# A change to a kernel

A Trainium2 kernel in raw Bass. Each change is traced through the code before it is run; then its result is given, and at the end why.

## The inputs

From the reference program:

~~~python
D_MODEL = 2048
BATCH = 1
SEQ = 256
DEPTH = 1
CHUNK = 64
N_META = 16
Q_BLOCK = 128
N_BRANCH = 2
BRANCH_WIDTH = D_MODEL // 2
HD_A = 128
H_A = BRANCH_WIDTH // HD_A
KV_A = H_A // 2
ROT_A = HD_A // 4
H_IDX = D_MODEL // 128
D_IDX = 64
ROT_IDX = D_IDX // 4
TOPK_MAX = 256
DK_B = 128
H_B = BRANCH_WIDTH // DK_B
DV_B = BRANCH_WIDTH // H_B
ROPE_THETA = 500000.0
EPS = 1e-6
SPLIT_SIZES = (H_A * HD_A, KV_A * HD_A, KV_A * HD_A, BRANCH_WIDTH,
               H_IDX * D_IDX, D_IDX, H_IDX,
               H_B * DK_B, H_B * DK_B, H_B * DV_B, BRANCH_WIDTH,
               N_BRANCH * D_MODEL)
N_IN = sum(SPLIT_SIZES)
GRID_W = 64
HEAD_DIM = 128
N_Q_HEADS = 8
N_KV_HEADS = 2
Q_PER_KV = N_Q_HEADS // N_KV_HEADS
ATTN_W = N_Q_HEADS * HEAD_DIM
KV_W = N_KV_HEADS * HEAD_DIM
ROPE_THETA_2 = 10000.0
HYENA_W = D_MODEL - ATTN_W
HYENA_GROUPS = 8
HYENA_ORDER = 2
SHORT_TAPS = 3
FILTER_EMB = 33
FILTER_HIDDEN = 64
DECAY_TARGET = 1e-2
FAST_DECAY_PCT = 0.3
def setup_inputs(seed=0):
    out = dict(first_inputs(seed))
    for name, value in second_inputs(seed + 1).items():
        if name != "x":
            out[name + "_2"] = value
    return out
def setup_inputs(seed=0):
    import zlib
    import numpy as np
    out = dict(_drawn_inputs(seed))
    spreads = {}
    factors = {'hgrn_lb_logits': 8.0,
     'norm_g': 3.246,
     'q_norm_g': 8.0,
     'k_norm_g': 8.0,
     'idx_k_norm_g': 5.973,
     'hgrn_out_norm_g': 17.35,
     'b_gate_2': 64.0,
     'hy_conv_b_2': 52.792,
     'flt_b1_2': 64.0,
     'flt_b2_2': 64.0,
     'flt_b3_2': 64.0,
     'flt_freq_2': 64.0,
     'q_norm_g_2': 37.091,
     'k_norm_g_2': 28.661,
     'mix_norm_g_2': 2.901,
     'flt_w1_2': 8.0,
     'flt_w2_2': 8.0,
     'flt_w3_2': 8.0,
     'flt_w4_2': 8.0,
     'ffn_norm_g_2': 8.0}
    for name, (base, spread) in spreads.items():
        noise = np.random.default_rng([zlib.crc32(name.encode()), seed]).standard_normal(out[name].shape)
        drawn = base * np.exp(spread * noise) if base else spread * noise
        out[name] = __import__('jax').numpy.asarray(drawn.astype(out[name].dtype))
    for name, factor in factors.items():
        out[name] = (out[name] * factor).astype(out[name].dtype)
    return out
~~~

## The kernel

This version passes the check below. Parts that the changes do not touch are left out, as marked.

~~~python
import math
from contextlib import ExitStack
import numpy as np
import concourse.bass as bass
from concourse import mybir
F32 = mybir.dt.float32
F32R = mybir.dt.float32r
I32 = mybir.dt.int32
ALU = mybir.AluOpType
ACT = mybir.ActivationFunctionType
AX_X = mybir.AxisListType.X
P = 128
D = 2048
T = 256
NT = T // P
META = 16
TM = META + T
KEYS = ((0, 72), (72, 72), (144, 128))
KT = D // P
W = 512
EPS = 1e-6
BW = D // 2
BKT = BW // P
HA, KVA, HD = 8, 4, 128
HI, DI = 16, 64
TOPK = 64
CHUNK = 64
ROT_A, ROT_I = HD // 4, DI // 4
THETA_1, THETA_2 = 500000.0, 10000.0
HB = 8
N_FIRST, N_STAGES, N_CONSTS, N_LATER = 2, 19, 7, 5
LEVELS = 7
C_QA, C_KA, C_VA, C_ZA, C_QI, C_KI = 0, 1024, 1536, 2048, 3072, 4096
C_WI, C_QB, C_FB, C_IB, C_ZB, C_GATES = 4160, 4176, 5200, 6224, 7248, 8272
HQ2, HKV2 = 8, 2
U_W = 3 * BW
PROJ2_W = U_W + BW + 2 * HKV2 * HD
FEATS, HID = 33, 64
D_FF = 5632
FKT = D_FF // P
GRID_W = 64
NEG, TAKEN, BIG = -2.0e38, -3.0e38, 1.0e30
ROUND = 12582912.0
PI_1 = 3.140625
PI_2 = float((np.array([math.pi - PI_1], np.float32).view(np.uint32) & np.uint32(0xFFFFF000)).view(np.float32)[0])
PI_3 = float(np.float32(math.pi - PI_1 - PI_2))
def hybrid_layers(nc, a, out):
    ctx = ExitStack()
    with ctx:
        base = 4224
        spot = [base]
        def at(name, shape, dt, offset):
            return nc.alloc_sbuf_tensor_at(name, shape, dt, offset=offset)
        def place(name, shape, dt=F32):
            t = at(name, shape, dt, spot[0])
            spot[0] += -(-4 * int(np.prod(shape[1:])) // 32) * 32
            return t
# ... lines 58 to 66 stand in the diff
        vec_a = place("vec_a", [P, 96])
        vec_b = place("vec_b", [P, 74])
        vec_c = place("vec_c", [P, 37])
        g_q = place("g_q", [P, HD])
        g_k = place("g_k", [P, HD])
        g_i = place("g_i", [P, DI])
        g_o = place("g_o", [P, HD])
        g_q2 = place("g_q2", [P, HD])
# ... lines 75 to 81 stand in the diff
        ones = place("ones", [P, 1])
        ms = place("ms", [P, 16])
        rt = place("rt", [P, 16])
        rs = place("rs", [P, 16])
        nw = place("nw", [P, 16])
        rx = place("rx", [P, 4])
        sm = place("sm", [P, 3, 4])
        lb = place("lb", [P, 3, HB])
        feat_sum = place("feat_sum", [P, P])
        w1_hi = place("w1_hi", [P, FEATS + 1], F32R)
# ... lines 92 to 97 stand in the diff
        rope_q = place("rope_q", [P, NT, 4, ROT_A // 2])
        rope_k = place("rope_k", [P, NT, 4, ROT_A // 2])
# ... lines 100 to 110 stand in the diff
        hf_lo = at("hf_lo", [P, KT - 2, T], F32R, f_at + 18 * KB + LINE)
        assert f_at + 32 * KB + LINE <= x1_at
        hm_hi = at("hm_hi", [P, KT, T], F32R, f_at + 64)
        hm_lo = at("hm_lo", [P, KT, T], F32R, f_at + 64 + 16 * KB)
        y_hi = at("y_hi", [P, 2, BKT, T], F32R, y0 + 64)
        y_lo = at("y_lo", [P, 2, BKT, T], F32R, y0 + 16 * KB + 64)
        kw_raw = at("kw_raw", [P, KT, DI + HI], F32, y0)
        kw_hi = at("kw_hi", [P, KT, DI + HI], F32R, y0 + 5 * KB)
# ... lines 119 to 125 stand in the diff
        stage_a = at("stage_a", [96, P], F32, d0 + 40 * KB)
        stage_b = at("stage_b", [74, P], F32, d0 + 41 * KB)
        stage_c = at("stage_c", [37, P], F32, d0 + 42 * KB)
        z = at("z", [P, NT, D], F32, d0)
        sq = at("sq", [P, W], F32, x1_at + 13 * KB)
        v = at("v", [P, len(KEYS), KVA * HD], F32, d0 + 16 * KB)
        fbt = at("fbt", [P, HB, TM], F32, d0 + 21 * KB + 512)
        ib = at("ib", [P, NT, BW], F32, d0 + 30 * KB)
        ibm = at("ibm", [META, BW], F32, d0 + 38 * KB)
        FM_SLOTS = 3
        ibt = at("ibt", [P, FM_SLOTS, TM], F32, d0 + 42 * KB)
# ... lines 137 to 165 stand in the diff
        hq = at("hq", [P, 4, T], F32, g0 + 3 * 4352)
        ql = at("ql", [P, 4, T], F32, g0 + 3 * 4352 + 4096)
        kl = at("kl", [P, 4, T], F32, g0 + 3 * 4352 + 2 * 4096)
        attn = at("attn", [P, NT, 4, P], F32, g0 + 3 * 4352 + 3 * 4096)
        state = at("state", [P, 4, P], F32, g0 + 3 * 4352 + 4 * 4096)
        klm = at("klm", [P, 4, META], F32, g0 + 3 * 4352 + 4 * 4096 + 2048)
        kd = at("kd", [P, 4, P], F32, d0 + 16 * KB)
        kdm = at("kdm", [META, 4, P], F32, d0 + 18 * KB)
        merged = at("merged", [P, NT, D], F32, d0 + 22 * KB)
        sg = at("sg", [P, 2, NT, W], F32, d0 + 38 * KB)
        sg_early = at("sg_early", [P, 2, 2, NT, W], F32, x1_at)
        mt = at("mt", [P, NT, W], F32, d0 + 46 * KB)
        junk2 = at("junk2", [P, D], F32, h_at)
        x1t_hi0 = at("x1t_hi0", [P, 4, T], F32R, d0 - LINE)
        x1t_lo0 = at("x1t_lo0", [P, 4, T], F32R, d0 + 4 * KB - LINE + 64)
        x1t = at("x1t", [P, 3, 2, 4, T], F32R, d0 + 8 * KB)
        filt = at("filt", [P, 2, 4, W], F32, d0 + 60 * KB)
        f_arg = at("f_arg", [P, P], F32, d0)
        f_n = at("f_n", [P, P], F32, d0 + 512)
        f_m = at("f_m", [P, P], F32, d0 + 1024)
        f_r = at("f_r", [P, P], F32, d0 + 1536)
        f_h = at("f_h", [P, P], F32, d0 + 2048)
        f_w2 = at("f_w2", [P, P], F32, d0 + 2560)
        f_w3 = at("f_w3", [P, P], F32, d0 + 3072)
        f_w4 = at("f_w4", [P, 2 * BW], F32, d0 + 4 * KB)
        decay = at("decay", [P, NT, BW], F32, d0 + 12 * KB)
        taps = at("taps", [P, 2, NT, BW], F32, d0 + 20 * KB)
        absd = at("absd", [P, 2, NT, BW], F32, d0 + 36 * KB)
        t_cos = at("t_cos", [P, 2, P], F32, d0 + 76 * KB)
# ... lines 195 to 201 stand in the diff
        uq = at("uq", [P, 2, NT, W], F32, h_at + 8 * KB)
        zt = at("zt", [P, NT, BW], F32, h_at + 8 * KB)
        sq2 = at("sq2", [P, W], F32, h_at + 16 * KB)
        u = at("u", [P, 2, 2, T], F32, d0 + 32 * KB)
        dgm = at("dgm", [P, T], F32, d0 + 46 * KB)
        onesm = at("onesm", [P, P], F32, d0 + 47 * KB)
        ukv = at("ukv", [P, NT, W], F32, d0 + 40 * KB)
        kt2 = at("kt2", [P, HKV2, T], F32, d0 + 44 * KB)
        p2 = at("p2", [P, 2, 2, T], F32, d0 + 46 * KB)
        pt2 = at("pt2", [P, 2, 2, NT, P], F32, d0 + 50 * KB)
        spec = at("spec", [P, 4, W], F32, d0 + 48 * KB)
# ... lines 213 to 219 stand in the diff
        mt2 = at("mt2", [P, 4, T], F32, h_at + 16 * KB)
        hid = at("hid", [P, FKT, T], F32, d0)
        hid_junk = at("hid_junk", [P, D], F32, d0)
        st_hi = at("st_hi", [P, 2, 4, T], F32R, d0 + 44 * KB + 64)
        st_lo = at("st_lo", [P, 2, 4, T], F32R, d0 + 52 * KB + 64)
        gact = at("gact", [P, 4, T], F32, d0 + 60 * KB + LINE)
        hact = at("hact", [P, 4, T], F32, d0 + 64 * KB + LINE)
        dg2 = at("dg2", [P, T], F32, d0 + 68 * KB + LINE)
        onesq2 = at("onesq2", [P, P], F32, d0 + 70 * KB)
        zf = at("zf", [P, 3, 3, P], F32, x1_at)
        prod = at("prod", [P, 3, P], F32, x1_at + 4608)
        rest = at("rest", [P, 3, P], F32, x1_at + 6144)
        part = at("part", [P, 3, P], F32, x1_at + 7680)
        names = ["total", "shift", "lost", "lost2"]
        gp = {n: at(n, [P, P], F32, x1_at + 9216 + 512 * i) for i, n in enumerate(names)}
        ps = [ctx.enter_context(nc.psum_tensor(f"ps{i}", [P, W], F32)) for i in range(8)]
        def sem(name):
            return ctx.enter_context(nc.semaphore(name))
        consts_in = sem("consts_in")
        later_in = sem("later_in")
        stages_in = sem("stages_in")
        squared = sem("squared")
        rs_ready = sem("rs_ready")
        turn_lo = sem("turn_lo")
        turn_hi = sem("turn_hi")
        turn_done = sem("turn_done")
        kw_stage = sem("kw_stage")
        kw_in = sem("kw_in")
        first_in = sem("first_in")
        x_in = [sem(f"x_in{c}") for c in range(4)]
        meta_in = sem("meta_in")
        meta_stage = sem("meta_stage")
        raw_first = sem("raw_first")
        first_hi = sem("first_hi")
        first_lo = sem("first_lo")
        warm_ready = sem("warm_ready")
        raw_in = [sem(f"raw_in{s}") for s in range(4)]
        split_hi = sem("split_hi")
        split_lo = sem("split_lo")
        half_done = sem("half_done")
        chunk_kept = sem("chunk_kept")
        dg_ready = sem("dg_ready")
        rsb_prod = sem("rsb_prod")
        rsb_kept = sem("rsb_kept")
        fm_kept = sem("fm_kept")
        fm_turned = sem("fm_turned")
# ... lines 266 to 398 left out
        CHUNKS2 = [U_W, U_W + W, U_W + BW] + [W * i for i in U_ORDER]
# ... lines 400 to 430 left out
        H_BANK = [2 + k % 6 for k in range(KT)]
        IDX_AT = QI_AT[1] + 7
        IDX_UNITS = [(0, list(range(e + 6 * u, min(e + 6 * u + 6, HI), 2))) for u in range(3) for e in range(2)] \
            + [(1, [h]) for h in range(HI)]
# ... lines 435 to 455 left out
        assert HG_AT[0] >= ZB_AT + 4 and TOP_AT[1] + 8 < ATT_AT + 2 * HA and HG_END[1] + 10 <= 8 * Q_P1
# ... lines 457 to 517 left out
        def _(sp):
# ... lines 519 to 545 left out
            sp.dma_start(kw_raw[:, :, :], tile_rows(w_in, 0, D, slice(C_KI, C_KI + DI + HI))).then_inc(kw_in, 16)
            def load_halves(q, w, c0):
                for s in range(4):
                    sp.wait_ge(split_lo, 8 * q + 2 * s - 6)
                    sp.dma_start(raw[:, s, :, :].rearrange("p k (e n) -> p (k e) n", e=2),
                                 tile_rows(w, (s % 2) * BW, BW, slice(c0 + (s // 2) * T, c0 + (s // 2) * T + T))
# ... lines 552 to 568 left out
            def load_branches2(j):
                for s in range(4):
# ... lines 571 to 573 left out
                    sp.dma_start(raw[:, s, :, :].rearrange("p k (e n) -> p (k e) n", e=2),
                                 tile_rows(w, 0, BW, slice(c0, c0 + T))).then_inc(raw_in[s], 16)
# ... lines 576 to 590 left out
            with sp.Fori(0, D_FF // W) as j:
                for i, w in enumerate((a["w_ffn_gate_2"][0], a["w_ffn_up_2"][0])):
                    for s in range(4):
                        sp.wait_ge(split_lo, 8 * (Q_FFN + i + 2 * j) + 2 * s - 6)
                        sp.dma_start(raw[:, s, :, :].rearrange("p k (e n) -> p (k e) n", e=2),
                                     tile_rows(w, (s // 2) * BW, BW, bass.ds(j * W + (s % 2) * T, T))
# ... lines 597 to 600 left out
            for s in range(4):
                q = Q_DOWN + FKT // 4 - 1
                sp.wait_ge(split_lo, 8 * q + 2 * s - 6)
                sp.dma_start(raw[:, s, :, :].rearrange("p (k e) n -> p k (e n)", e=2),
                             tile_rows(a["w_ffn_down_2"][0], D_FF - 4 * P + (s % 2) * 2 * P, 2 * P,
                                       slice((s // 2) * BW, (s // 2) * BW + BW))).then_inc(raw_in[s], 16)
# ... lines 607 to 613 left out
        def _(pool):
# ... lines 615 to 635 left out
            const_loads = [
                (rope_a[:, :, :, :], a["c_rope_a"][META:TM].rearrange("(b p) c n -> p b c n", p=P)),
                (rope_am[:, :, :], a["c_rope_a"][0:META]),
                (rope_i[:, 0:NT, :, :], a["c_rope_i"][META:TM].rearrange("(b p) c n -> p b c n", p=P)),
                (rope_i[:, NT, :, :], a["c_rope_i"][0:P]),
                (g_q[:, :], a["q_norm_g"].broadcast_to([P, HD])),
                (g_k[:, :], a["k_norm_g"].broadcast_to([P, HD])),
                (g_i[:, :], a["idx_k_norm_g"].broadcast_to([P, DI])),
# ... lines 644 to 651 left out
            assert len(later_loads) == N_LATER
            assert len(const_loads) == N_CONSTS and len(stage_loads) == N_STAGES
# ... lines 654 to 710 left out
            for table, name in ((t_cos, "c_cos"), (t_sin, "c_sin"), (i_cos, "c_icos"), (i_sin, "c_isin")):
# ... lines 712 to 715 left out
        def _(act):
# ... lines 717 to 738 left out
            def keep_h_hi(k):
                act.wait_ge(h_turned, k + 1)
                act.activation(h_hi[:, k, META:TM], ps[H_BANK[k]][:, 0:T], ACT.Copy, scale=vec_a[:, k:k + 1]
# ... lines 742 to 782 left out
            def keep_chunk(n):
# ... lines 784 to 790 left out
                elif c0 < C_KI:
                    dst = [qi[:, b, c0 - C_QI:c0 - C_QI + W] for b in range(NT)]
                elif c0 < C_FB:
                    dst = [qb[:, b, c0 - C_QB:c0 - C_QB + W] for b in range(NT)]
                elif c0 < C_GATES:
                    dst = [z[:, b, BW + c0 - C_ZB:BW + c0 - C_ZB + W] for b in range(NT)]
# ... lines 797 to 828 left out
            def squares(heads):
                act.wait_ge(rs_ready, n_roots[0])
                for i, (p, src, col) in enumerate(heads):
                    ins = act.activation(sqj[0:p, :], src, ACT.Square, accum_out=ms[0:p, col:col + 1])
# ... lines 833 to 852 left out
            def attention_step(g):
# ... lines 854 to 889 left out
                if r == 0 and 0 <= i < NT * HA:
# ... lines 891 to 894 left out
                    ins = keep_bank(pt[0:72, i % 2, 0:2, :].rearrange("p k n -> p (k n)"), bank, 72)
                    if i >= HA:
                        ins = keep_bank(pt[:, i % 2, 2, :], bank, P, c0=2 * P)
                    ins.then_inc(pt_kept, 1)
                for b in range(NT):
                    if g == ZA_AT + 2 * b:
# ... lines 901 to 904 left out
                        act.activation(silu_a[:, :], z[:, b, 0:BW], ACT.Sigmoid).then_inc(za_sig, 1)
                    if g == ZB_AT + 2 * b:
# ... lines 907 to 910 left out
                        act.activation(silu_a[:, :], z[:, b, BW:D], ACT.Sigmoid).then_inc(zb_sig, 1)
            def hgrn_step(g, half):
# ... lines 913 to 934 left out
                for c in range(NT):
                    if e == 7 + 2 * c:
                        act.wait_ge(hb_kept, 2 * half + c + 1)
                        squares([(P, qb[:, c, (4 * half + i) * HD:(4 * half + i + 1) * HD], 4 * c + i) for i in range(4)])
# ... lines 939 to 943 left out
            def branch_step(g):
                if 2 <= g < KT // 2:
                    for k in (2 * g, 2 * g + 1):
                        keep_h_hi(k)
                if g == META_AT + 2:
                    act.wait_ge(meta_stage, 2)
                    act.activation(h_hi[:, :, 0:META], mg[:, :, :], ACT.Copy).then_inc(meta_stage, 1)
                if g == KW_AT - 2:
                    act.wait_ge(kw_in, 16)
                    act.activation(kw_hi[:, :, :], kw_raw[:, :, :], ACT.Copy).then_inc(kw_stage, 1)
                if g == KW_AT + 3:
                    act.wait_ge(kw_stage, 3)
                    act.activation(kwt[:, :], ps[2][0:DI + HI, 0:TM], ACT.Copy).then_inc(kw_stage, 1)
# ... lines 957 to 969 left out
                if g == KWT_AT + 2:
                    act.wait_ge(kw_stage, 5)
                    for i in range(3):
                        p = META if i == 2 else P
                        ins = act.activation(kiw[0:p, i, :], ps[5][0:p, i * (DI + HI):(i + 1) * (DI + HI)],
# ... lines 975 to 1043 left out
            def attention2_step(g):
# ... lines 1045 to 1064 left out
                if r == 0 and 0 <= i < 8:
                    b, h = i // 4, 2 * (i % 4)
                    act.wait_ge(o_prod, base_i + i + 1)
                    act.activation(ya_hi[:, h:h + 2, b * P:(b + 1) * P],
# ... lines 1069 to 1089 left out
            def hyena_step(g):
# ... lines 1091 to 1109 left out
                if 0 <= w < 4:
                    act.wait_ge(z_turned, 4)
                    for i in (2 * w, 2 * w + 1):
                        act.activation(ut[:, 2 * BKT + i, :], ut[:, 2 * BKT + i, :], ACT.Copy,
                                       scale=vec_a[:, 64 + i:65 + i]).then_inc(z_biased, 1)
                for i in range(4):
                    if g == ZS_AT[i] + 2:
# ... lines 1117 to 1119 left out
                        act.activation(even[:, :], ps[ZS_BANK[i][0]][:, :], ACT.Copy).then_inc(z_even, 1)
# ... lines 1121 to 1189 left out
        def _(dve):
# ... lines 1191 to 1240 left out
            dve.tensor_copy(vec_a[:, 0:KT], ps[1][:, 0:KT]).then_inc(vec_kept, 1)
            dve.wait_ge(vec_kept, 1)
            def keep_h_lo(k):
                dve.wait_ge(h_hi_kept, k + 1)
                dve.scalar_tensor_tensor(h_lo[:, k, META:TM], ps[H_BANK[k]][:, 0:T], vec_a[:, k:k + 1],
                                         h_hi[:, k, META:TM].bitcast(F32), ALU.mult, ALU.subtract).then_inc(h_lo_kept, 1)
# ... lines 1247 to 1280 left out
            qi_h = qi[:, :, :].rearrange("p b (h d) -> p b h d", d=DI)
# ... lines 1282 to 1299 left out
            def norm_step(g):
                if g == KI_AT:
                    dve.wait_ge(kw_stage, 6)
                    head_norm(kiw[:, :, 0:DI], P, NT + 1, DI, g_i)
                if g == KI_AT + 1:
                    half = ROT_I // 2
                    tmp = [sq[:, i * 3 * half:(i + 1) * 3 * half].rearrange("p (g d) -> p g d", d=half)
                           for i in range(4)]
                    rotate(kiw[:, :, 0:half], kiw[:, :, half:2 * half], rope_i[:, :, 0, :], rope_i[:, :, 1, :], tmp)
                if g == KI_AT + 2:
                    for i in range(2):
                        dve.tensor_copy(ki2[:, :, i, :], kiw[:, :, 0:DI])
                    dve.tensor_scalar(wi[:, :, :], kiw[:, 0:NT, DI:DI + HI], HI ** -0.5 * DI ** -0.5, None,
                                      ALU.mult).then_inc(ki_ready, 1)
                    dve.wait_ge(ki_ready, 1)
                if g == KIT_AT + 2:
                    dve.wait_ge(ki_turned, 1)
                    dve.tensor_copy(kit[:, :], ps[2][:, 0:TM]).then_inc(ki_kept, 1)
                for i in range(2):
                    for b in range(NT):
                        if g == QI_AT[i] + b:
                            dve.wait_ge(chunk_kept, kept_by(CHUNK_OF[C_QI + i * W]))
                            rotate_heads(qi_h[:, b, 8 * i:8 * i + 8, :], P, 8, ROT_I // 2, rope_i[:, b],
                                         (qi_ready, NT * i + b + 1))
                    if g == QI_AT[i] + 5:
                        dve.wait_ge(qi_turned, i + 1)
                        for p in range(2):
                            x = 4 * i + 2 * p
                            ins = dve.tensor_copy(qit[:, x:x + 2, :].rearrange("p h t -> p (h t)"), ps[6 + p][:, :])
# ... lines 1329 to 1348 left out
            def select_step(g):
                u = g - IDX_AT - 2
                if 0 <= u < len(IDX_UNITS):
# ... lines 1352 to 1354 left out
                    for x, h in enumerate(heads):
                        src = relu[:, u % 2, x * nk:(x + 1) * nk]
                        added = unit_heads_before(u) + x
                        if added % HI == 0:
                            ins = dve.tensor_scalar(score[:, b, 0:nk], src, wi[:, b, h:h + 1], None, ALU.mult)
                        else:
                            dve.wait_ge(idx_acc, added)
                            ins = dve.scalar_tensor_tensor(score[:, b, 0:nk], src, wi[:, b, h:h + 1],
                                                           score[:, b, 0:nk], ALU.mult, ALU.add)
                        ins.then_inc(idx_acc, 1)
                for b in range(NT):
# ... lines 1366 to 1369 left out
                    if slot == 0:
                        dve.wait_ge(idx_acc, HI * (b + 1))
# ... lines 1372 to 1380 left out
            def softmax_step(g):
# ... lines 1382 to 1404 left out
                for b in range(NT):
                    if g == ZA_AT + 2 * b:
                        dve.wait_ge(za_sig, 2 * b + 1)
                        dve.tensor_tensor(z[:, b, 0:BW], z[:, b, 0:BW], silu_a[:, :], ALU.mult).then_inc(za_sig, 1)
                    if g == OA_AT + b:
                        dve.wait_ge(za_sig, 4)
                        dve.wait_ge(o_kept, NT * HA)
                        dve.tensor_tensor(z[:, b, 0:BW], z[:, b, 0:BW], oa[:, b, :], ALU.mult).then_inc(ya_ready, 1)
                    if g == ZB_AT + 2 * b:
                        dve.wait_ge(zb_sig, 2 * b + 1)
                        dve.tensor_tensor(z[:, b, BW:D], z[:, b, BW:D], silu_a[:, :], ALU.mult).then_inc(zb_sig, 1)
                    if g == ZB_AT + 2 * b + 1:
                        dve.wait_ge(zb_sig, 2 * b + 2)
                        dve.wait_ge(later_in, 16 * N_LATER)
                        zb_h = z[:, b, BW:D].rearrange("p (h d) -> p h d", d=HD)
                        link(dve.tensor_tensor(zb_h, zb_h, g_o[:, :].unsqueeze(1).broadcast_to([P, HB, HD]), ALU.mult))
            def hgrn_step(g, half):
# ... lines 1422 to 1500 left out
                for c in range(NT):
                    if e == 6 + 2 * c:
                        dve.wait_ge(hb_prod, 2 * half + c + 1)
                        dve.tensor_copy(qb[:, c, half * W:half * W + W], ps[6 + c][:, :]).then_inc(hb_kept, 1)
                if e == 9:
                    dve.wait_ge(squared, (3 + half + 1) * NT)
                    rstd(P, 8, HD)
                    for c in range(NT):
                        for i in range(4):
                            cols = slice((h0 + i) * HD, (h0 + i + 1) * HD)
                            zz = z[:, c, BW + (h0 + i) * HD:BW + (h0 + i + 1) * HD]
                            ins = dve.scalar_tensor_tensor(zz, qb[:, c, cols], rs[:, 4 * c + i:4 * c + i + 1], zz,
                                                           ALU.mult, ALU.mult)
                    ins.then_inc(y_ready, 1)
            def branch_step(g):
                if 2 <= g < KT // 2:
                    for k in (2 * g, 2 * g + 1):
                        keep_h_lo(k)
                if g == META_AT + 2:
                    dve.wait_ge(meta_stage, 1)
                    dve.tensor_tensor(mg[:, :, :], ps[2][:, 0:KT * META].rearrange("p (k t) -> p k t", t=META),
                                      vec_a[:, 0:KT].unsqueeze(2).broadcast_to([P, KT, META]),
                                      ALU.mult).then_inc(meta_stage, 1)
                if g == META_AT + 3:
                    dve.wait_ge(meta_stage, 3)
                    dve.tensor_tensor(h_lo[:, :, 0:META], mg[:, :, :], h_hi[:, :, 0:META].bitcast(F32),
                                      ALU.subtract).then_inc(meta_stage, 1)
                if g == KW_AT - 2:
                    dve.wait_ge(kw_stage, 1)
                    dve.tensor_tensor(kw_lo[:, :, :], kw_raw[:, :, :], kw_hi[:, :, :].bitcast(F32),
                                      ALU.subtract).then_inc(kw_stage, 1)
                if g == VEC_AT + 2:
                    for i, (bank, c0, dst, first, n) in enumerate(((6, 0, vec_a, KT, 96), (7, 0, vec_b, 0, 74),
# ... lines 1534 to 1650 left out
            def filter_step(g):
# ... lines 1652 to 1707 left out
                if g == SPEC_AT + 1:
                    dve.wait_ge(f_norm, 1)
                    dve.reciprocal(inv_norm[:, :], ps[2][:, 0:BKT]).then_inc(inv_kept, 1)
# ... lines 1711 to 1761 left out
            def attention2_step(g):
# ... lines 1763 to 1783 left out
                if r == 0 and 0 <= i < 8:
                    b, h = i // 4, 2 * (i % 4)
                    dve.wait_ge(ya_hi_kept, i + 1)
                    dve.tensor_tensor(ya_lo[:, h:h + 2, b * P:(b + 1) * P],
                                      ps[ATT2_BANK[i % 3]][:, 0:2 * P].rearrange("p (h t) -> p h t", t=P),
                                      ya_hi[:, h:h + 2, b * P:(b + 1) * P].bitcast(F32),
# ... lines 1790 to 1806 left out
            def hyena_step(g):
# ... lines 1808 to 1837 left out
                if g == Z_AT:
                    dve.wait_ge(u_conv, 16)
                    dve.tensor_tensor(ut[:, 2 * BKT:, :], ut[:, 2 * BKT:, :], ut[:, BKT:2 * BKT, :],
                                      ALU.mult).then_inc(z_ready, 1)
                for i in range(4):
                    if g == ZX_AT[i]:
# ... lines 1844 to 1846 left out
                        dve.tensor_tensor(zx[:, part, 0, :], even[:, :], odd, ALU.add)
                        a_, b_ = ((odd, even[:, :]), (even[:, :], odd))[1 - part]
# ... lines 1849 to 1876 left out
                for r in range(4):
                    if g == YH_AT[r] + 4:
# ... lines 1879 to 1884 left out
                        for x in range(2):
                            i = 2 * r + x
                            cols = slice(x * T, (x + 1) * T)
                            dve.scalar_tensor_tensor(tmp[:, cols].rearrange("p (n s) -> p s n", s=2),
                                                     ps[6 + r % 2][:, cols].rearrange("p (s n) -> p s n", s=2),
                                                     inv_norm[:, i:i + 1],
                                                     ut[:, 2 * BKT + i, :].rearrange("p (n s) -> p s n", s=2),
# ... lines 1892 to 2030 left out
        def _(pe):
            def product(dst, left, w_h, w_l, first, last):
                hi, lo = left
                pe.matmul(dst, hi, w_h, start=first, stop=False)
                pe.matmul(dst, hi, w_l, start=False, stop=False)
                return pe.matmul(dst, lo, w_h, start=False, stop=last)
# ... lines 2037 to 2067 left out
                                pe.wait_ge(br_half, 16)
                            held = [v for v in range(w) if TURNS[e][v][1] == bank]
                            if held:
                                pe.wait_ge(turn_lo, 8 * e + held[-1] + 1)
                            for x in range(2):
                                for b in range(NT):
                                    c = (2 * w + x) * P
                                    ins = pe.transpose(ps[bank][:, x * T + b * P:x * T + (b + 1) * P],
                                                       src[:, b, c:c + P], ident[:, :])
                            ins.then_inc(turn_done, 1)
            def turned(e, h):
                pe.wait_ge(turn_lo, 8 * e + h + 1)
            def x1_tile(k, i):
                cols = slice(i * P, (i + 1) * P)
                return x1t_row(k, cols)
            def chunk(q, halves, left, dsts, width=W, step=None, new=None, fresh=False):
                n = 2 * len(halves)
                for x, h in enumerate(halves):
                    if new is not None:
                        turned(new, h)
                    if fresh:
                        pe.wait_ge(y_lo_kept, max(h + 1, 2))
                    first_step = isinstance(q, int) and q == 0 and h == 0
                    if isinstance(q, int) and q == 0 and h:
                        pe.wait_ge(h_lo_kept, 2 * h + 2)
                    if first_step:
                        for e in range(2):
                            pe.wait_ge(h_lo_kept, e + 1)
                            pe.wait_ge((first_lo, split_lo)[e], 1)
                            for i, dst in enumerate(dsts):
                                ins = product(dst, left(e, i), w_hi[:, 0, e, 0:width], w_lo[:, 0, e, 0:width],
                                              e == 0, False)
                    else:
                        pe.wait_ge(split_hi, 8 * q + h + 1)
                        for e in range(2):
                            k = 2 * x + e
                            for i, dst in enumerate(dsts):
                                by_high(dst, left(k, i), w_hi[:, h % 4, e, 0:width], k == 0)
                        pe.wait_ge(split_lo, 8 * q + h + 1)
                        for e in range(2):
                            k = 2 * x + e
                            for i, dst in enumerate(dsts):
                                ins = pe.matmul(dst, left(k, i)[0], w_lo[:, h % 4, e, 0:width],
                                                start=False, stop=(k == n - 1))
                    ins.then_inc(half_done, 1)
                    if step is not None:
                        step(8 * q + h)
# ... lines 2115 to 2121 stand in the diff
                    f = 2 * FM.index(q) + half
                    if h % 4 == 0:
                        if q in (CHUNK_OF[C_KA], CHUNK_OF[C_FB]):
                            pe.wait_ge(chunk_kept, kept_by(q - 2 + half))
                        if f >= 2:
                            pe.wait_ge(fm_kept, 2 * f - 2)
                    by_tile(q, h, 4 * (h % 4), h_moving, [ps[3 * half + x][:, 0:TM] for x in range(2)], KT - 1)
                    step(8 * q + h)
                    turn_step(8 * q + h)
            def turn_units(g):
                for n in FM_BACK:
                    c0 = CHUNKS[n][0]
                    for u in range(4):
                        if g == 8 * n + 3 + 4 * (u // 2) + FM_TURN + 2 * (u % 2):
                            t = fm_turn(n, u)
                            pe.wait_ge(fm_kept, fm_unit(n, u) + 1)
                            pe.wait_ge(ki_kept, 1)
                            if t:
                                pe.wait_ge(fm_back, t)
                            if c0 == C_IB and u == 0:
                                pe.wait_ge(o_kept, NT * HA)
                            src = (ibt if c0 >= C_IB else kvt)[:, t % FM_SLOTS, :]
                            if c0 == C_VA:
                                for b, (k, n_k) in enumerate(KEYS):
                                    ins = pe.transpose(ps[2][0:n_k, b * P:(b + 1) * P], src[:, k:k + n_k], ident[:, :])
                                ins.then_inc(fm_turned, 1)
                                continue
                            pe.transpose(ps[2][0:META, 0:P], src[:, 0:META], ident[:, :])
                            for b in range(NT):
                                ins = pe.transpose(ps[2][:, (b + 1) * P:(b + 2) * P],
                                                   src[:, META + b * P:META + (b + 1) * P], ident[:, :])
                            ins.then_inc(fm_turned, 1)
            def h_tile(k, i):
                cols = slice(0, META) if i == 2 else slice(META + i * P, META + (i + 1) * P)
                return h_hi[:, k, cols], h_lo[:, k, cols]
            def merged_tile(k, i):
                cols = slice(i * P, (i + 1) * P)
                return hm_hi[:, k, cols], hm_lo[:, k, cols]
            def warm(n, cols=W):
                for _ in range(n):
                    pe.matmul(ps[0][:, 0:cols], junk[:, 0:P], junk[:, 0:cols], start=True, stop=True)
            def turn_h(k):
                if k % 4 == 0:
                    pe.wait_ge(x_in[k // 4], 16 * NT)
                if k >= 6:
                    pe.wait_ge(h_lo_kept, k - 6 + 1)
# ... lines 2168 to 2174 left out
            pe.transpose(ps[1][:, 0:KT], stage_a[0:KT, :], ident[0:KT, 0:KT]).then_inc(vec_turned, 1)
# ... lines 2176 to 2180 left out
            def attention_step(g):
# ... lines 2182 to 2189 left out
                for x in range(2):
                    if g == QI_AT[x] + 2:
                        pe.wait_ge(qi_ready, NT * x + NT)
                        pe.wait_ge(qi_kept, 1) if x else pe.wait_ge(rsb_kept, 1)
                        for i in range(4):
                            for b in range(NT):
                                c = (i % 2) * T + b * P
                                ins = pe.transpose(ps[6 + i // 2][:, c:c + P],
                                                   qi[:, b, (4 * x + i) * P:(4 * x + i + 1) * P], ident[:, :])
                        ins.then_inc(qi_turned, 1)
                u = g - IDX_AT
                if 0 <= u < len(IDX_UNITS) and u % 2 == 0:
# ... lines 2202 to 2208 left out
                    for x in range(len(heads)):
                        for e in range(2):
                            h = IDX_UNITS[u + e][1][x]
                            rows = slice(e * DI, e * DI + DI)
                            ins = pe.matmul(ps[6 + e][:, x * nk:(x + 1) * nk], qit[rows, h // 2, b * P:(b + 1) * P],
                                            kit[rows, 0:nk], start=True, stop=True)
# ... lines 2215 to 2243 left out
                if r == 0 and 0 <= i < NT * HA:
# ... lines 2245 to 2248 left out
                    for k, (_k0, n_k) in enumerate(KEYS[0:2 + b]):
                        ins = pe.matmul(dst, pt[0:n_k, i % 2, k, :], v[0:n_k, k, cols], start=(k == 0), stop=(k == 1 + b))
# ... lines 2251 to 2270 left out
            def hgrn_step(g, half):
# ... lines 2272 to 2275 left out
                if e == 4:
# ... lines 2277 to 2281 left out
                    for i in range(2):
                        for x in range(2):
                            for b in range(NT):
                                h = h0 + 2 * i + x
                                ins = pe.transpose(ps[6 + i][:, x * T + b * P:x * T + (b + 1) * P],
                                                   qb[:, b, h * HD:(h + 1) * HD], ident[:, :])
# ... lines 2288 to 2325 left out
                    ins.then_inc(st_prod, 1)
                    pe.wait_ge(kd_kept, 2 * half + 2)
                    for i in range(4):
                        ins = pe.matmul(ps[7][:, i * P:(i + 1) * P], kd[:, i, :], ib[:, 0, vals[i]], start=True, stop=True)
                    ins.then_inc(st_prod, 1)
                for c in range(NT):
                    if e == 4 + 2 * c:
                        pe.wait_ge(st_kept, 2 * half + c + 1)
                        for i in range(4):
                            dst = ps[6 + c][:, i * P:(i + 1) * P]
                            pe.matmul(dst, attn[:, c, i, :], ib[:, c, vals[i]], start=True, stop=False)
                            ins = pe.matmul(dst, ql[:, i, c * P:(c + 1) * P], state[:, i, :], start=False, stop=True)
                        ins.then_inc(hb_prod, 1)
            def y_step(g):
                for i, (at_slot, bank) in enumerate(YT):
                    if g == at_slot:
                        if i < 4:
                            pe.wait_ge(ya_ready, NT)
                        else:
                            pe.wait_ge(y_ready, 2)
                        if i in (2, 3):
                            pe.wait_ge(hb_kept, 4)
                        if i in (4, 5):
                            pe.wait_ge(chunk_kept, N_PROJ)
                        if i > 5:
                            pe.wait_ge(y_lo_kept, i - 1)
                        for e in range(2):
                            k = 2 * (i % 4) + e
                            for b in range(NT):
                                c = (i // 4) * BW + k * P
                                ins = pe.transpose(ps[bank][:, e * T + b * P:e * T + (b + 1) * P], z[:, b, c:c + P],
                                                   ident[:, :])
                        ins.then_inc(y_turned, 1)
            def branch_step(g):
                y_step(g)
                if g < KT // 2 - 2:
                    for k in (2 * g + 4, 2 * g + 5):
                        turn_h(k)
                if g == META_AT:
                    pe.wait_ge(meta_in, 16)
                    pe.wait_ge(h_lo_kept, KT - 3)
                    for k in range(KT):
                        ins = pe.transpose(ps[2][:, k * META:(k + 1) * META], xm[:, k * P:(k + 1) * P],
                                           ident[0:META, 0:META])
                    ins.then_inc(meta_stage, 1)
                if g == KW_AT:
# ... lines 2372 to 2379 stand in the diff
                    pe.wait_ge(vec_kept, 4)
                    n = DI + HI
                    for i in range(3):
                        cols = slice(0, META) if i == 2 else slice(META + i * P, META + (i + 1) * P)
                        ins = pe.transpose(ps[5][0:META if i == 2 else P, i * n:(i + 1) * n], kwt[:, cols],
                                           ident[0:n, 0:n])
                    ins.then_inc(kw_stage, 1)
                if g == VEC_AT:
                    pe.wait_ge(stages_in, 16 * N_STAGES)
                    for bank, c0, src, n in ((6, 0, stage_a, 96), (7, 0, stage_b, 74), (7, P, stage_c, 37), (7, 2 * P, stage_g, 32)):
                        pe.transpose(ps[bank][:, c0:c0 + n], src[0:n, :], ident[0:n, 0:n]).then_inc(vec_turned, 1)
                if g == RSB_AT:
                    pe.wait_ge(dg_ready, 1)
                    pe.wait_ge(vec_kept, 4)
                    pe.matmul(ps[7][:, 0:TM], onesq[:, :], dg[:, :], start=True, stop=True).then_inc(rsb_prod, 1)
                attention_step(g)
                turn_units(g)
                for half in range(2):
                    hgrn_step(g, half)
            for n, (c0, width, m) in enumerate(CHUNKS):
                if m:
                    chunk_fm(n, branch_step)
                    continue
                if n - 2 in FM:
                    pe.wait_ge(fm_kept, fm_unit(max(x for x in FM if x < n), 1 + 2 * (n % 2)) + 1)
                elif n >= 2:
                    pe.wait_ge(chunk_kept, kept_by(n - 2))
                bank = 3 * (n % 2)
                chunk(n, range(8), h_tile, [ps[bank + b][:, 0:width] for b in range(NT)], width, branch_step)
            def filter_step(g):
                for i, w in ((1, f_w2), (2, f_w3)):
                    if g == SIN_AT[i - 1] + 1:
                        pe.wait_ge(fw_in, 16 * 4)
                        pe.wait_ge(f_h_ready, i)
                        pe.matmul(ps[3 * i - 3][:, 0:P], w[:, :], f_h[:, :], start=True, stop=True).then_inc(f_prod, 1)
                for c in range(2):
                    if g == TAPS_AT[c]:
                        pe.wait_ge(f_h_ready, 3)
                        pe.wait_ge(late_in, 16 * 4)
                        pe.wait_ge(br_kept, 4)
                        if c:
                            pe.wait_ge(f_banks, 1)
                        for part in range(2):
                            i = 2 * part + c
                            for half in range(2):
                                rows = slice(HID * half, HID * half + HID)
                                pe.matmul(ps[OUT_BANK[2 * half + part]][:, :], f_h[rows, :],
                                          f_w4[rows, i * W:(i + 1) * W], start=True, stop=True).then_inc(f_out, 1)
                if g == SPEC_AT - 1:
# ... lines 2429 to 2431 left out
                    for i in range(BKT):
# ... lines 2433 to 2436 left out
                if r == 0 and 0 <= i < 4:
# ... lines 2438 to 2442 left out
                    for b in range(NT):
                        left = (t_cos, t_sin)[part][:, b, :]
# ... lines 2445 to 2524 left out
            def hyena_step(g):
# ... lines 2526 to 2529 left out
                if 0 <= w < 4:
# ... lines 2531 to 2534 left out
                    for x in range(4):
                        i = 4 * (w % 2) + x
                        src = ut[:, 2 * BKT + i, :].rearrange("p (n s) -> p s n", s=2)[:, b, :]
                        ins = pe.transpose(ps[ZT_BANK[w]][:, x * P:(x + 1) * P], src, ident[:, :])
                    ins.then_inc(z_turned, 1)
                for i in range(4):
                    if g == ZS_AT[i]:
# ... lines 2542 to 2545 left out
                        for b in range(NT):
                            ins = pe.matmul(ps[ZS_BANK[i][b]][:, :], (t_cos, t_sin)[part][:, b, :],
# ... lines 2548 to 2573 left out
            def ya_moving(k):
                return ya_hi[:, k, :], ya_lo[:, k, :]
            def gate2(q):
                c = GATE_QUAD.index(q)
                for h in range(8):
# ... lines 2579 to 2584 left out
                    chunk_wide(q, h, 4 * (h % 4), x1_moving, (3 * (1 - half), 3 * (1 - half) + 1), KT - 1, branch2_step)
            def branches2(q):
                j = P_QUAD.index(q)
                pe.wait_ge(yh_lo_kept, 4)
                for h in range(8):
# ... lines 2590 to 2592 left out
                    chunk_wide(q, h, 4 * (h % 2), (yh_moving, ya_moving)[i], ((2, 5), (6, 7))[half], BKT - 1)
            def chunk_u(n, step):
                q, m = Q_PROJ2 + n, n - 3
                for h in range(8):
# ... lines 2597 to 2602 left out
                    by_tile(q, h, 4 * (h % 4), x1_moving, [ps[3 * (1 - half) + x][:, 0:T] for x in range(2)], KT - 1)
# ... lines 2604 to 2626 left out
            def chunk_ff(q, banks, new=None, step=None):
                for h in range(8):
                    if new is not None:
                        turned(new, 2 * (2 * (h // 4) + h % 2) + 1)
                    by_tile(q, h, 8 * (h // 4) + 4 * (h % 2), ht_moving,
                            [ps[banks[2 * (h // 2 % 2) + x]][:, 0:T] for x in range(2)], KT - 1)
# ... lines 2633 to 2664 left out
            def down_last(k, par):
                pe.wait_ge(hs_lo, k + 1)
                for h in range(8):
                    s = 2 * (h // 2 % 2) + h % 2
                    outs = [(4 * b + 2 * (h // 4) + e, e, slice(b * P, (b + 1) * P)) for e in range(2) for b in range(NT)]
                    if h == 7:
                        pe.wait_ge(split_lo, 8 * (Q_DOWN + k) + h + 1)
                        for bank, e, cols in outs:
                            product(ps[bank][:, :], (st_hi[:, par, s, cols], st_lo[:, par, s, cols]),
# ... lines 2674 to 2690 left out
def constants():
# ... lines 2692 to 2697 left out
    c = {"c_ident": np.eye(P, dtype=f), "c_rope_a": rope(ROT_A), "c_rope_i": rope(ROT_I)}
# ... lines 2699 to 2712 left out
    at = np.arange(T, dtype=f)
# ... lines 2714 to 2726 left out
    deltas = np.abs(np.linspace(math.log(1e-2) / 1.5, math.log(1e-2) / 0.3, BW, dtype=f))
# ... lines 2728 to 2753 left out
~~~

## The check

Each version is built for the chip and then run in the instruction-level simulator with its race detector on. The run must end, and the outputs must be finite and agree with the reference within bounds. A version can fail by a data race, a semaphore race, a deadlock, NaN or inf, wrong values, a read of memory that it has not written, or a refusal by the build. The simulator fills memory that was never written with NaN and refuses most reads of bytes that still belong to an earlier tile.

## Change 1, to the kernel above

~~~diff
--- before.py
+++ after.py
@@ -58,9 +58,12 @@
         raw = place("raw", [P, 4, 4, W])
         w_hi = place("w_hi", [P, 4, 2, W], F32R)
         w_lo = place("w_lo", [P, 4, 2, W], F32R)
+        LINE, PHASE, HROW = 256, 64, 320
+        spot[0] += (PHASE - spot[0]) % LINE
         h_at = spot[0]
-        h_hi = place("h_hi", [P, KT, TM], F32R)
-        h_lo = place("h_lo", [P, KT, TM], F32R)
+        h_hi = at("h_hi", [P, KT, HROW], F32R, h_at)
+        h_lo = at("h_lo", [P, KT, HROW], F32R, h_at + 4 * KT * HROW)
+        spot[0] += 4 * (2 * KT * HROW - HROW + TM)
         x1_at = spot[0]
         x1 = place("x1", [P, NT, D])
         ident = place("ident", [P, P])
@@ -75,7 +78,7 @@
         g_k2 = place("g_k2", [P, HD])
         rope_a = place("rope_a", [P, NT, 2, ROT_A // 2])
         rope_am = place("rope_am", [META, 2, ROT_A // 2])
-        rope_i = place("rope_i", [P, NT + 1, 2, ROT_I // 2])
+        rope_i = at("rope_i", [P, NT + 1, 2, ROT_I // 2], F32, h_at + 4 * TM)
         rope_2 = place("rope_2", [P, NT, 2, 2, 32])
         masks_at = spot[0]
         masks = place("masks", [P, LEVELS + 1, P], I32)
@@ -92,6 +95,7 @@
         w1_lo = place("w1_lo", [P, FEATS])
         inv_norm = place("inv_norm", [P, BKT])
         top8 = place("top8", [P, 8])
+        stage_g_at = spot[0]
         stage_g = place("stage_g", [P, P])
         vec_g = place("vec_g", [P, 32])
         rsb = place("rsb", [P, TM])
@@ -100,11 +104,10 @@
         rope_km = place("rope_km", [META, 4, ROT_A // 2])
         rsq = place("rsq", [P, 2, NT, 4])
         gcol = place("gcol", [P, 1])
-        LINE, PHASE = 256, 64
         d0 = spot[0] + (PHASE - spot[0]) % LINE + LINE
         KB = 1024
-        y0 = d0 + 56 * KB
-        assert y0 + 34 * KB <= nc.sbuf_usable_end, (y0 + 34 * KB, nc.sbuf_usable_end)
+        y0 = d0 + 53 * KB + 512
+        assert y0 + 32 * KB + 64 <= nc.sbuf_usable_end, (y0 + 32 * KB, nc.sbuf_usable_end)
         f_at = h_at + (PHASE - h_at) % LINE
         hf_hi = at("hf_hi", [P, KT, T], F32R, f_at)
         hf_lo01 = at("hf_lo01", [P, 2, T], F32R, f_at + 16 * KB + 64)
@@ -119,7 +122,7 @@
         kw_lo = at("kw_lo", [P, KT, DI + HI], F32R, y0 + 10 * KB)
         mg = at("mg", [P, KT, META], F32, y0 + 20 * KB)
         kwt = at("kwt", [DI + HI, TM], F32, y0 + 15 * KB)
-        sqj = at("sqj", [P, P], F32, y0 + 31 * KB + 512)
+        sqj = at("sqj", [P, P], F32, stage_g_at)
         xt = at("xt", [P, NT, D], F32, d0)
         xm = at("xm", [META, D], F32, d0 + 16 * KB)
         junk = at("junk", [P, D], F32, d0 + 32 * KB)
@@ -137,29 +140,29 @@
         kvt = at("kvt", [P, FM_SLOTS, TM], F32, d0 + 34 * KB)
         dg = at("dg", [P, TM], F32, d0 + 31 * KB)
         onesq = at("onesq", [P, P], F32, d0 + 33 * KB)
-        qb = at("qb", [P, NT, BW], F32, d0 + 46 * KB)
+        qb = at("qb", [P, NT, BW], F32, d0 + 45 * KB + 512)
         qa = at("qa", [P, NT, HA * HD], F32, d0 + 22 * KB)
         oa = at("oa", [P, NT, HA * HD], F32, d0 + 22 * KB)
         ka = at("ka", [P, NT, KVA * HD], F32, d0 + 38 * KB)
         kam = at("kam", [META, KVA * HD], F32, d0 + 54 * KB)
-        qi = at("qi", [P, NT, HI * DI], F32, d0 + 46 * KB)
+        qi = at("qi", [P, NT, HI * DI], F32, d0 + 45 * KB + 512)
         k0 = d0 + 43 * KB
         kiw = at("kiw", [P, NT + 1, DI + HI], F32, k0)
         ki2 = at("ki2", [P, NT + 1, 2, DI], F32, k0 + 960)
-        a0 = y0
+        a0 = d0 + 56 * KB
         qt = at("qt", [P, HA, T], F32, a0)
         kt = at("kt", [P, KVA, TM], F32, a0 + 8 * KB)
-        qit = at("qit", [P, HI // 2, T], F32, a0 + 14 * KB)
-        kit = at("kit", [P, TM], F32, a0 + 22 * KB)
-        wi = at("wi", [P, NT, HI], F32, a0 + 24 * KB + 512)
-        s0 = a0 + 24 * KB + 640
+        qit = at("qit", [P, HI // 2, T], F32, a0 + 12 * KB + 512)
+        kit = at("kit", [P, TM], F32, a0 + 20 * KB + 512)
+        wi = at("wi", [P, NT, HI], F32, a0 + 21 * KB + 768)
+        s0 = a0 + 22 * KB
         score = at("score", [P, NT, TM], F32, s0)
         relu = at("relu", [P, 2, 2 * TM], F32, s0 + 2176)
         logit = at("logit", [P, 2, TM], F32, s0 + 2176)
-        silu_a = at("silu_a", [P, BW], F32, a0 + 18 * KB)
+        silu_a = at("silu_a", [P, BW], F32, a0 + 16 * KB + 512)
         prob = at("prob", [P, 2, TM], F32, s0 + 2 * 2176)
-        pt = at("pt", [P, 2, 3, P], F32, a0 + 14 * KB)
-        g0 = a0
+        pt = at("pt", [P, 2, 3, P], F32, a0 + 12 * KB + 512)
+        g0 = d0 + 54 * KB
         forget = at("forget", [P, 4, TM], F32, g0)
         back = at("back", [P, 4, TM], F32, g0 + 4352)
         hkey = at("hkey", [P, 4, TM], F32, g0 + 2 * 4352)
@@ -195,7 +198,7 @@
         t_sin = at("t_sin", [P, 2, P], F32, d0 + 78 * KB)
         i_cos = at("i_cos", [P, 2, P], F32, d0 + 56 * KB)
         i_sin = at("i_sin", [P, 2, P], F32, d0 + 58 * KB)
-        even = at("even", [P, W], F32, d0 + 88 * KB)
+        even = at("even", [P, W], F32, h_at + 36 * KB)
         zx = at("zx", [P, 2, 2, W], F32, d0 + 40 * KB)
         ut = at("ut", [P, 3 * BKT, T], F32, h_at)
         qt2 = at("qt2", [P, HQ2, T], F32, h_at)
@@ -213,7 +216,7 @@
         sg2 = at("sg2", [P, 2, 2, NT, W], F32, d0 + 32 * KB)
         ft = at("ft", [P, 2, W], F32, masks_at)
         rope_q2 = at("rope_q2", [P, NT, 2, 4, 32], F32, masks_at)
-        ya_hi = at("ya_hi", [P, BKT, T], F32R, d0 + 80 * KB)
+        ya_hi = at("ya_hi", [P, BKT, T], F32R, d0 + 76 * KB)
         ya_lo = at("ya_lo", [P, BKT, T], F32R, f_at + 24 * KB)
         yh = at("yh", [P, 2, 2, BKT // 2, T], F32R, d0 + 60 * KB)
         merged2 = at("merged2", [P, KT, T], F32, h_at)
@@ -2115,7 +2118,7 @@
                     if isinstance(q, int):
                         turn_step(8 * q + h)
             def h_moving(k):
-                return h_hi[:, k, :], h_lo[:, k, :]
+                return h_hi[:, k, 0:TM], h_lo[:, k, 0:TM]
             def chunk_fm(q, step):
                 for h in range(8):
                     half = h // 4
@@ -2372,8 +2375,8 @@
                     pe.wait_ge(kw_stage, 2)
                     pe.wait_ge(meta_stage, 4)
                     for k in range(KT):
-                        ins = product(ps[2][0:DI + HI, 0:TM], (kw_hi[:, k, :], kw_lo[:, k, :]), h_hi[:, k, :],
-                                      h_lo[:, k, :], k == 0, k == KT - 1)
+                        ins = product(ps[2][0:DI + HI, 0:TM], (kw_hi[:, k, :], kw_lo[:, k, :]), h_hi[:, k, 0:TM],
+                                      h_lo[:, k, 0:TM], k == 0, k == KT - 1)
                     ins.then_inc(kw_stage, 1)
                 if g == KWT_AT:
                     pe.wait_ge(kw_stage, 4)
~~~

### Trace

1. Hunks in order.
   - `h_hi`/`h_lo` get row pitch 320 and a 64-mod-256 start.
   - `rope_i` moves to `h_at + 4 * TM`.
   - `stage_g_at` is recorded, and `sqj` later moves onto it.
   - `y0` goes from `d0 + 56 KB` to `d0 + 53.5 KB`, with a new end assert.
   - `qb`, `qi`, `a0`, `qit`, `kit`, `wi`, `s0`, `silu_a`, `pt` and `g0` are repacked.
   - `even` goes to `h_at + 36 KB`, and `ya_hi` from `d0 + 80 KB` to `d0 + 76 KB`.
   - `h_moving` and the KW product slice `0:TM`.
   - No semaphore, bank or loop changes.

2. Rows of h. Row 0 of `h_hi` holds bytes 0..1087 of a 1280-byte pitch. `rope_i` is [P, 3, 2, 8], 48 floats, 192 bytes: 1088..1279, exactly the gap. Do writes to h reach it? `h_hi[:, k, META:TM]` and `h_hi[:, :, 0:META]` stop at column 272. Matmul operands are now `h_hi[:, k, 0:TM]`, 272 columns, and `h_tile` slices inside TM, so NaN gap columns are not read there. The last printed readers of `rope_i` are the `QI_AT` and `KI_AT` rotations, which belong to the first projection. Overlays such as `hm_hi`, `junk2` and `ut` serve later phases. Closed on the printed lines.

3. Space, in bytes. `base` 4224 + `raw` 32768 + two weight halves of 16384 = 69760. 69760 mod 256 = 128, so the pad is 192 and `h_at` = 69952. h takes 4 * (10240 - 48) = 40768, so `x1_at` = 110720. `x1` and `ident` bring 127616. Vectors and gains through `g_k2` bring 131296. `rope_a` 256, `rope_am` 128, `rope_2` 1024 and `masks` 4096 bring 136800. `ones` through `top8` bring 138176. `stage_g`, `vec_g` and `rsb` bring 139904. `rope_q` through `gcol` bring 141280. Then `d0` = 141280 + 96 + 256 = 141632. The asserted end is d0 + 54784 + 32768 + 64 = 229248. The earlier end was 227904. The active size that the Trainium skill's SBUF page gives is 224 KiB = 229376, so 128 bytes remain against that. The same page also speaks of a 16 KiB scratch carveout, but the earlier version already ended above that line and built. The exact `nc.sbuf_usable_end` is not printed; a refusal stays possible but is not shown.

4. First-layer repacking.
   - `kt` ends at a0 + 8192 + 4352 = 12544, below `qit` and `pt` at 12800. `qit` ends at 20992, where `kit` starts. `kit` ends at 22080, below `wi` at 22272, and `wi` ends at 22400, below `s0` at 22528. `prob` ends at s0 + 6528, so d0 + 86400, inside the asserted 87616.
   - `silu_a` spans a0 + 16896..20992 and `pt` ends at a0 + 15872: disjoint.
   - `ibt` ends at d0 + 43008 + 3264 = 46272 and `ki2` at d0 + 44032 + 960 + 1536 = 46528, both below `qb`/`qi` at 46592, which end at 54784 = `y0`.
   - `g0` = d0 + 55296 lies past `qb`. `klm` ends at g0 + 13056 + 16384 + 2048 + 256 = 31744, so d0 + 87040: inside.
   - `kw_raw` now spans d0 + 53.5..58.5 KB and covers `kam` at 54..56 KB. `kw_raw` is last read by the split at `KW_AT - 2`; the slot that writes `kam` is left out, so this point stays unresolved but is an early-against-later use.

5. `sqj` over `stage_g`. Could a square overwrite `stage_g` before its transpose? At `VEC_AT` PE transposes `stage_g`. At `KWT_AT` PE does `pe.wait_ge(vec_kept, 4)` before raising `kw_stage` to 5, and ACT fills `kiw` after `act.wait_ge(kw_stage, 5)`. `vec_kept` reaches 4 only after the DVE copies that follow `VEC_AT`, so ACT fills `kiw` after the transpose. Whether any `squares` call is earlier lies in left-out lines.

6. `even` at h_at + 36864..38912 is inside the h block (40768). `ut` ends at h_at + 24576, `ya_lo` at f_at + 32 KB with f_at = h_at, and `sq2` and `mt2` lie below 20 KB. Disjoint.

7. `ya_hi`. [P, 8, 256] at 4 bytes is 8192 bytes, so it now spans d0 + 76..84 KB. The unchanged `t_cos` is at d0 + 76 KB and `t_sin` at d0 + 78 KB, each [P, 2, P], 1024 bytes. So `ya_hi` rows 0 and 2 cover t_cos and t_sin exactly (a row is 1 KB). Before, 80..88 KB cleared both. Are the lifetimes apart?

8. `ya_hi` is written in `attention2_step`: `act.activation(ya_hi[:, h:h + 2, b * P:(b + 1) * P], ...` for i = 0..7. i = 0 writes heads 0,1 for b = 0; i = 1 writes heads 2,3; i = 4 writes b = 1 of heads 0,1. It is read by `ya_moving` in `branches2`, after `pe.wait_ge(yh_lo_kept, 4)`, so it must live across the end of the Hyena work. The tables are read in the filter transform, `left = (t_cos, t_sin)[part][:, b, :]`, and again at `ZS_AT[i]`: `(t_cos, t_sin)[part][:, b, :]`.

9. Could all ZS reads precede attention? The slot constants are left out, but buffers constrain them. `CHUNKS2` starts with q and k/v, then the u chunks. `ukv` at d0 + 40..44 KB, `kt2` at 44..46 and `p2` at 46..50 feed attention. `zx` at d0 + 40..48 KB is written at `ZX_AT[i]` from the ZS results. The printed buffers show no other home for v than `ukv`, so a `zx` write must follow the attention products. `qt2` likewise sits on `ut` rows 0..7, which the u chunks fill. ZS produces what ZX consumes through `even` (a single buffer), so the later ZS steps come after the first ZX, hence after `ya_hi`. The printed table load in pool is one loop over four tables, and no reload is visible.

10. Order or race? ACT issues the ya_hi copies after `o_prod` from PE, past the filter's reads on PE. The ZS matmuls depend on `z_biased`, which ACT raises later in its stream. The two sides look ordered, so the detector has little to flag. PE then multiplies z by attention outputs in place of cosines (row 0 over `t_cos[:, 0:2]`) and sines (row 2 over `t_sin`). The values are finite: neither buffer is unwritten. The Hyena output then goes wrong, through `yh` into the second layer.

11. Weighing. The overlap of `ya_hi` with `t_cos`/`t_sin` is a byte fact; its lifetime clash follows from the alias of `zx` with `ukv`, with slot numbers unseen. A build refusal at 229248 bytes and a race on a table read are the lesser possibilities. The forecast is a run that ends with finite wrong outputs.

Verdict before the run: it gives wrong values (chance of passing: 14 in 100).

### Result

The version read memory that it had not written, or went out of bounds.

~~~text
RuntimeError: Attempt to read data for sbuf tensor t_cos_170 (id: 127) accessed memory that's potentially conflicting with
  - ya_hi_192 (line 53, 
~~~

## Trying a fix

Steps 7 to 9 found this fault: the message names `t_cos` as read and `ya_hi` as the conflicting owner, and is cut after "line 53,". The tables need bytes outside `ya_hi` and `yh`; the unused kilobytes behind `i_cos` and `i_sin` also mend `t_sin`, while `ya_hi` stays inside the smaller block.

~~~diff
--- before.py
+++ after.py
@@ -195,6 +195,6 @@
         taps = at("taps", [P, 2, NT, BW], F32, d0 + 20 * KB)
         absd = at("absd", [P, 2, NT, BW], F32, d0 + 36 * KB)
-        t_cos = at("t_cos", [P, 2, P], F32, d0 + 76 * KB)
-        t_sin = at("t_sin", [P, 2, P], F32, d0 + 78 * KB)
+        t_cos = at("t_cos", [P, 2, P], F32, d0 + 57 * KB)
+        t_sin = at("t_sin", [P, 2, P], F32, d0 + 59 * KB)
         i_cos = at("i_cos", [P, 2, P], F32, d0 + 56 * KB)
         i_sin = at("i_sin", [P, 2, P], F32, d0 + 58 * KB)
~~~

Each table takes 1 KB, so the four fill 56 to 60 KB exactly. `spec` ends at 56 KB and `filt` and `yh` start at 60 KB; `st_lo` comes later. The new places lie in old `y_hi` bytes, as `i_cos` does, so the shared table load is likely ordered already. Its wait is left out, and a later fault hidden by the stopped run is the main risk; a pass is expected. Chance of passing: 85 in 100.

The patched version passed the check.

The pass confirms that moving the tables cures the fault: `ya_hi` keeps its new place, no order is added, and no other part of change 1 is given up. The forecast guessed at the left-out wait of the table load; the run shows no conflict there, but not which line orders it. The two table moves were not tested apart, and the patched version was not run on a chip.

## Why change 1 failed

The check states the rule that decides the case: most reads of bytes that still belong to an earlier tile are refused. The result shows it applied to bytes placed under two names. Before the change, `ya_hi` began above both tables, which protected them.

A chip would be harmed: it has one set of bytes, so the matmul would take attention outputs for cosines. That run is not made.

The trace in hindsight. Steps 7 to 9 reached the cause; the forecast went wrong in step 10: "The values are finite: neither buffer is unwritten." It assumed that a read under the name of a table, of bytes written under `ya_hi`, would merely return wrong data. The stated check "refuses most reads of bytes that still belong to an earlier tile", and the two names come from separate `at(...)` calls, so the refusal comes before any output is compared. Step 11 should have ranked that outcome first; it does not list it even among the lesser possibilities.

Step 9 is also looser than it sounds: "a `zx` write must follow the attention products" supposes `ukv` is filled first, which it infers from the head of `CHUNKS2`. Its "so the later ZS steps come after the first ZX" does not follow either: the single `even` holds back the copies into `even`, while the ZS matmuls write PSUM banks `ZS_BANK[i]`, whose numbers and waits are left out. The message bears out that a table read follows a `ya_hi` write.

Step 10 says that the ZS matmuls "depend on `z_biased`". The printed lines do not show this: ACT raises `z_biased` only after `z_turned` has reached 4, for the in-place scaling of `ut`, and the waits at `ZS_AT[i]` are left out.

Step 3 stands: the patched version keeps the same asserted end, 229248 bytes, and builds. The repacking of steps 2, 4, 5 and 6 is also in the patched version.

To carry over. When a change moves a hand-placed buffer, compute its span and compare it with every buffer that overlaps it, moved or not. Shared bytes must not be written under one name between a write under the other name and the last read of what that write left, and the waits must hold that order. Most reads under another name of overwritten bytes are refused by this check before values are compared.
